# Forward pass of a conditioned transformer with recurrent, convolutional and attention mixers

A Trainium2 kernel in Tile, and a series of changes to it. Each change is traced through the code, then its result is given.

The kernel keeps the residual stream as eight fp32 tiles `xT` of 128 by 512, and holds the input of a projection as a high part `aH` and a low part `aL`, so that `mm3` forms a product from three matmuls. `mixer1` walks a list from `PLAN`, whose items project, run recurrent steps, gate, normalise and split; `even` and `odd` interleave attention units with the next projections through `pipe`, `stream` and `weave`. Weights arrive by DMA through `weights`, are split on ScalarE and VectorE, and rotate through the slots of `wp`, one load ahead of use in `ahead`. TensorE accumulates in PSUM, ScalarE and VectorE read it out, and dependencies are taken from the order in which the code reads and writes each tile.

## The kernel

This version passes the check below. Parts that the changes do not touch are left out, as marked.

~~~python
import math
from contextlib import ExitStack
from itertools import islice
import numpy as np
import concourse.bass as bass
import concourse.tile as tile
from concourse import mybir
F32 = mybir.dt.float32
F32R = mybir.dt.float32r
I32 = mybir.dt.int32
AF = mybir.ActivationFunctionType
ALU = mybir.AluOpType
AX = mybir.AxisListType
PSUM = bass.MemoryType.PSUM
D = 1024
KT = 8
T = 512
EPS = 1e-6
HID = 2816
HT = 22
HALF = 11
NEG = -1e30
CTX = (0, 256)
LAT = (256, 512)
ALL = (0, 512)
PV = {}
# ... lines 27 to 31 left out
NPV = _off
RV = {"bv": (0, 512), "bs": (512, 256), "slg": (768, 256), "slb": (1024, 256)}
NRV = 1280
# ... lines 35 to 37 left out
CS = {"ident": (0, 128), "mf": (128, 128), "mb": (256, 128)}
NCS = 384
CG = {"sel": (0, 512), "reset": (512, 512)}
NCG = 1024
GN = {(0, 0, 1): 0, (0, 1, 1): 1, (0, 0, 2): 2, (0, 1, 2): 3, "final": 4,
# ... lines 43 to 45 left out
LOW = 300
LOWC = 600
MPE = (4,)
HSB = 2
LOWN = 300
SMM = 0
STOP = 2
TAIL = 2
HEAD = 2
PTACT = True
MANUAL = False
LATE = 4
RATE = {"ev": 0.6, "evo": 1.5, "od": 1.8, "odo": 1.0, "odv": 5.0}
RS = 2
VN = 4
START = (5, 6)
PE_C = [1, 3, 4]
PACE = {"m1": 0.0, "w1": 4.0, "o": 0.5, "f00": 5.0, "d00": 4.0, "f01": 1.5, "d01": 1.0, "f10": 1.0, "d10": 1.0}
DO = lambda names: [("do", t) for t in names.split()]
PLAN = [DO("a0 g0") + [("low", LOWC, "conv", 0)] + DO("a1 g1") + [("low", LOWC, "conv", 1)] + DO("S0")
        + DO("k2 k3 q0 q1 q2 q3 V0 V1")
        + [("step", 0, 0, True, True, True)] + DO("u0") + [("step", 1, 1, True, True, True), ("work",)] + DO("u1") + [("sgu_norm",)]
        + [("step", 1, 0, False, True, True), ("work",)] + DO("o0") + [("step", 0, 1, False, True, True), ("conv_norm",), ("work",)] + DO("o1")
        + [("step", 2, 0, False, True, True), ("sgu_mix", 0), ("sgu_mix", 1), ("work",)]
        + DO("o2 o3") + [("low", LOW, "mods"), ("gate",), ("post", 1), ("post", 0), ("work",), ("step", 3, 1, False, True, True), ("split", CTX, range(KT)), ("work",)]
        + [("step", 3, 0, False, False, True), ("step", 2, 1, False, False, True), ("post", 3), ("post", 2), ("out",), ("split", LAT, range(KT))],
        DO("k2 k3 V0 V1") + [("step", 0, 0, True, True, False)] + DO("a0 g0") + [("conv", 0)] + [("step", 1, 1, True, True, False)] + DO("a1 g1")
        + [("step", 1, 0, False, True, False)] + DO("q0 q1") + [("step", 0, 1, False, True, False)] + DO("q2 q3") + [("conv", 1)]
        + [("step", 2, 0, False, True, True)] + DO("S0") + [("step", 3, 1, False, True, True)] + DO("u0 u1") + [("sgu_norm",)]
        + [("step", 3, 0, False, False, True), ("conv_norm",)] + DO("o0") + [("step", 2, 1, False, False, True), ("sgu_mix", 0), ("sgu_mix", 1)]
        + DO("o1 o2 o3") + [("split", LAT, range(4, KT)), ("gate",), ("post", 3), ("post", 2), ("early",), ("split", LAT, range(4))]]
EV = ["k", "v", "qa0", "qa1", "qb0", "qb1"]
OD = ["k0", "q0", "k1", "q1", "k2", "q2", "k3", "q3", "v0", "v1", "v2", "v3"]
class Net:
    def __init__(self, ctx, tc, i, o, dbg=None):
        self.tc, self.nc, self.i, self.o, self.dbg = tc, tc.nc, i, o, dbg or {}
        nc = self.nc
        self.glob = ctx.enter_context(tc.tile_pool(name="glob", bufs=1))
        self.wp = ctx.enter_context(tc.tile_pool(name="wp", bufs=3))
        self.mp = ctx.enter_context(tc.tile_pool(name="mp", bufs=2))
        self.np_ = ctx.enter_context(tc.tile_pool(name="np", bufs=2))
        self.ps = ctx.enter_context(tc.tile_pool(name="ps", bufs=3, space=PSUM))
# ... lines 88 to 93 left out
        self.cols = g.tile([128, 4 * KT], F32, name="cols")
        nc.sync.dma_start(out=self.cols, in_=i["ccol"])
        nc.scalar.activation(out=self.cols, in_=self.cols, func=AF.Silu)
        self.cst = g.tile([128, NCS], F32, name="cst")
        nc.sync.dma_start(out=self.cst, in_=i["cst"])
        self.ident = self.C("ident")
        self.gn = g.tile([128, 9, KT], F32, name="gn")
        nc.sync.dma_start(out=self.gn, in_=i["gn"])
        self.mb_t = g.tile([128, 4, 48], F32, name="modb")
        nc.sync.dma_start(out=self.mb_t, in_=i["modb"])
        self.cv = [None, None]
        self.xT = [g.tile([128, T], F32, name=f"xT{k}") for k in range(KT)]
        self.ones = g.tile([128, 128], F32, name="ones")
        nc.vector.memset(self.ones, 1.0)
        self.aH = [g.tile([128, T], F32R, name=f"aH{k}") for k in range(KT)]
        self.aL = [g.tile([128, T], F32R, name=f"aL{k}") for k in range(KT)]
# ... lines 110 to 112 left out
    def cvec(self, b, s):
        nc = self.nc
        t = self.cv[s] = self.mp.tile([128, D], F32, tag="cv", name=f"cv{b}{s}")
# ... lines 116 to 120 left out
    def mod_new(self, b, l):
        self.mod[b, l] = self.glob.tile([128, 2, 48], F32, name=f"mod{b}{l}")
        for w in (1, 2):
            self.modA[b, l, w] = self.glob.tile([128, 2, KT], F32, name=f"modA{b}{l}{w}")
# ... lines 125 to 128 left out
    def mod_tile(self, b, l, j, streams, w=None):
        nc = self.nc
        m = self.mod[b, l]
        if w is None:
            w = self.mp.tile([128, D], F32, tag="mw", bufs=2, name=f"mw{b}{l}{j}")
        nc.sync.dma_start(out=w, in_=self.i["modw"][b, l, j])
        for s in streams:
            junk = self.mp.tile([128, D], mybir.dt.bfloat16, tag="junk", bufs=1, name="junk")
# ... lines 137 to 164 left out
    def start(self):
        nc = self.nc
        with ExitStack() as ctx:
            mf = ctx.enter_context(self.tc.tile_pool(name="mf", bufs=4))
            pp = ctx.enter_context(self.tc.tile_pool(name="nps", bufs=1, space=PSUM))
            pc, pb, pr, pm = [pp.tile([128, T], F32, name=n) for n in ("npc", "npb", "pr", "pm")]
            self.cvec(0, 1)
            self.cvec(0, 0)
            acc = None
            for k in range(KT):
                nc.sync.dma_start(out=self.xT[k], in_=self.i["xT"][:, k, :])
                sq = mf.tile([128, T], F32, tag="sq", name="sq")
                nc.scalar.activation(out=sq, in_=self.xT[k], func=AF.Square)
                if acc is None:
                    acc = sq
                elif k < KT - 1:
                    a2 = mf.tile([128, T], F32, tag="sqa", name="sqa")
                    nc.vector.tensor_tensor(out=a2, in0=acc, in1=sq, op=ALU.add)
                    acc = a2
            def between(k):
                if k == RS:
                    self.rstd_rows([acc, sq], T, 1.0 / D, pc, pb)
                self.mod_tile(0, 0, k, (1, 0), mf.tile([128, D], F32, tag="mw", name=f"mw00{k}"))
                if k in START:
                    self.pre.append(self.weights(self.i["win1"][0][len(self.pre)]))
            self.mods_pe(1, lambda: mf.tile([128, D], F32, tag="mn", name="mn"), pr, pm, between)
            for s, cols in ((1, CTX), (0, LAT)):
                for k in range(KT):
                    self.apply(self.xT, k, cols, self.modA[0, 0, 1][:, s, k:k + 1], self.mod[0, 0][:, s, k:k + 1], pb[:, cols[0]:cols[1]])
    def mod_queue(self, b, l, tiles, streams):
        for j in tiles:
            self.bg.append((len(streams), lambda j=j: self.mod_tile(b, l, j, streams), (b, l, j // 8)))
    def work(self, n):
        self.credit = min(self.credit + n, 2.0 * n + 4.0)
        while self.bg and self.credit >= self.bg[0][0]:
# ... lines 200 to 210 left out
    def mvec(self, b, l, c, s):
        return self.mod[b, l][:, s, 8 * c:8 * c + 8]
    def rsq(self, x, n, scale, alone=False):
        nc = self.nc
        t_ = lambda nm: self.np_.tile([128, 8], F32, tag=nm, name=nm)[:, :n]
# ... lines 216 to 218 left out
        if alone and self.long is not None:
            self.tc.add_manual_dep(r.ins, self.long.name, mybir.DependencyInfo(mybir.DependencyClass.NoSync, mybir.DependencyReason.DATA),
# ... lines 221 to 228 left out
    def rstd_rows(self, sqs, n, scale, pc, pb):
# ... lines 230 to 236 left out
        dg = self.np_.tile([128, T], F32, tag="dg", bufs=1, name="dg")
# ... lines 238 to 240 left out
    def rstd(self, src, cols, pc, pb):
# ... lines 242 to 245 left out
        for k in range(KT):
            sq = self.np_.tile([128, 256], F32, tag="sq", bufs=3, name="sq")
# ... lines 248 to 252 left out
            else:
                a2 = self.np_.tile([128, 256], F32, tag="sqa", name="sqa")
# ... lines 255 to 257 left out
    def norm(self, src, cols, A, B, room=None):
# ... lines 259 to 261 left out
        with ExitStack() as ctx:
            if room is None:
                pp = ctx.enter_context(self.tc.tile_pool(name="nps", bufs=1, space=PSUM))
                room = lambda nm: pp.tile([128, T], F32, name=nm)
# ... lines 266 to 269 left out
    def apply(self, src, k, cols, a, b, pb):
        nc = self.nc
        c0, c1 = cols
        t = self.np_.tile([128, 256], F32, tag="xn", name="xn")[:, :c1 - c0]
# ... lines 274 to 276 left out
        self.fence = nc.vector.scalar_tensor_tensor(out=lo, in0=t, scalar=b, in1=hi, op0=ALU.add, op1=ALU.subtract).ins
    def split_plain(self, x, hi, lo):
        self.nc.scalar.copy(out=hi, in_=x)
        self.fence = self.nc.vector.tensor_tensor(out=lo, in0=x, in1=hi, op=ALU.subtract).ins
    def weights(self, src, n=1024):
# ... lines 282 to 285 left out
        raw = pool.tile([128, 1024], F32, tag="raw" + tg, name="raw", **kw)
        nc.sync.dma_start(out=raw[:, :n], in_=src)
        hi = pool.tile([128, 1024], F32R, tag="hi" + tg, name="whi", **kw)
        nc.scalar.copy(out=hi[:, :n], in_=raw[:, :n])
        lo = pool.tile([128, 1024], F32R, tag="lo" + tg, name="wlo", **kw)
        nc.vector.tensor_tensor(out=lo[:, :n], in0=raw[:, :n], in1=hi[:, :n], op=ALU.subtract)
        return hi, lo
    def more_weights(self, pool, n):
        self.wsrc = [(self.wp, "")] * 3 + [(pool, f"x{j}") for j in range(n)]
        self.wcount = 0
    def less_weights(self):
        self.wsrc = [(self.wp, "")]
    def mm3(self, out, wh, wl, xh, xl, start, stop):
        mm = self.nc.tensor.matmul
        mm(out=out, lhsT=wh, rhs=xh, start=start, stop=False)
        mm(out=out, lhsT=wh, rhs=xl, start=False, stop=False)
        mm(out=out, lhsT=wl, rhs=xh, start=False, stop=stop)
    def accA(self, outs, ws, xs, cols, first=True, last=True):
        c0, c1 = cols
        H, L = xs
        n = len(H)
        for k in range(n):
            q = slice(128 * k, 128 * k + 128)
            for out, w in zip(outs, ws):
                self.mm3(out, w[0][:, q], w[1][:, q], H[k][:, c0:c1], L[k][:, c0:c1], first and k == 0, last and k == n - 1)
    def accB(self, out, ws, t):
        for k in range(KT):
            w, q = ws[k // 4], slice(256 * (k % 4), 256 * (k % 4) + 256)
            xh, xl = self.aH[k][:, 128 * t:128 * t + 128], self.aL[k][:, 128 * t:128 * t + 128]
            self.mm3(out, xh, xl, w[0][:, q], w[1][:, q], k == 0, k == KT - 1)
    def mm_tile(self, name="mm"):
        return self.ps.tile([128, T], F32, tag="mm", name=name)
    @staticmethod
    def order(n, colsets, head, tail):
        if len(colsets) == 1:
            return [(j, colsets[0]) for j in range(n)]
# ... lines 322 to 325 left out
    def residual(self, j, ps, cols, gains):
        nc = self.nc
        c0, c1 = cols
        for s, (a, b) in ((1, CTX), (0, LAT)):
            a, b = max(a, c0), min(b, c1)
            if a < b:
# ... lines 332 to 334 left out
                self.fence = r.ins
    def part(self, p, w, ks, cols, first, last):
        c0, c1 = cols
        for n, k in enumerate(ks):
# ... lines 339 to 354 left out
    def ffn(self, gu, dn, colsets, gains, phase, after=None):
# ... lines 356 to 358 left out
        with self.tc.tile_pool(name="ffn", bufs=1) as fp:
# ... lines 360 to 363 left out
            for hf in range(2):
                tg = "" if both else str(hf) + "_"
                hH = [fp.tile([128, w_h], F32R, tag=f"hH{tg}{i}", name=f"hH{i}") for i in range(HALF)]
                hL = [fp.tile([128, w_h], F32R, tag=f"hL{tg}{i}", name=f"hL{i}") for i in range(HALF)]
                hs.append((hH, hL))
                ws = {}
                for i, cols in self.order(HALF, colsets, HEAD if hf == 0 else 0, 0):
# ... lines 371 to 381 left out
                    sg = fp.tile([128, T], F32, tag="sg", bufs=2, name="sg")
                    nc.scalar.activation(out=sg[:, :n], in_=pg[:, :n], func=AF.Silu)
                    h = fp.tile([128, T], F32, tag="hf", bufs=2, name="hf")
# ... lines 385 to 394 left out
    def down(self, dns, colsets, gains, hs, pace, skew, after=None):
# ... lines 396 to 399 left out
        for j, cols in (self.order(KT, colsets, 0, TAIL if skew else 0) if both else [(j, LAT) for j in range(KT)]):
            c0, c1 = cols if both else (0, 256)
            p = self.mm_tile("pd")
            for n, (q, a, b) in enumerate(todo):
                if (j, n) not in ws:
                    ws[j, n] = self.weights(dns[q][j][:, 128 * a:128 * b], 128 * (b - a))
                H, L = hs[q]
# ... lines 407 to 412 left out
    def mixer1(self, l, pace):
        nc, tc = self.nc, self.tc
        last = l == 1
        with ExitStack() as ctx:
            mx = ctx.enter_context(tc.tile_pool(name="mx", bufs=1))
            pp = ctx.enter_context(tc.tile_pool(name="pp", bufs=1, space=PSUM))
            pv = mx.tile([128, NPV], F32, name="pv")
            nc.sync.dma_start(out=pv, in_=self.i["pv1"][l])
            sel = mx.tile([128, 512], F32, name="sel")
            nc.sync.dma_start(out=sel, in_=self.i["cstg"][:, 0:512])
            rv = mx.tile([128, NRV], F32, name="rv")
            nc.sync.dma_start(out=rv, in_=self.i["rv1"][l:l + 1, :].to_broadcast([128, NRV]))
            sgb = mx.tile([128, 2, 128], F32, name="sgb")
            nc.sync.dma_start(out=sgb, in_=self.i["sgub"][l])
            sws = mx.tile([128, 4, 128], F32, name="sws")
            nc.sync.dma_start(out=sws, in_=self.i["sguw"][l])
            def V(name, j=0):
                return pv[:, PV[name][0] + j:PV[name][0] + j + 1]
            def R(name):
                return rv[:, RV[name][0]:RV[name][0] + RV[name][1]]
            def temp(name):
                return mx.tile([128, T], F32, tag="tmp", bufs=2, name=name)
            qT = mx.tile([128, 4, T], F32, name="qT")
            kT = mx.tile([128, 4, T], F32, name="kT")
            va = mx.tile([128, 4, 4, 129], F32, name="va")
            nc.vector.memset(va[:, :, :, 128:129], 1.0)
            so_ = mx.tile([128, 4, T], F32, name="so")
            so = [so_[:, h, :] for h in range(4)]
            u_ = mx.tile([128, 2, T], F32, name="uT")
            uT = [u_[:, h, :] for h in range(2)]
            vs = mx.tile([128, 4, 256], F32, name="vs")
            cv = [mx.tile([128, T], F32, name=f"cv{h}") for h in range(2)]
            pc = [mx.tile([128, 286], F32, name=f"pc{h}") for h in range(2)]
            px0 = mx.tile([128, 4, 94], F32, name="px0")
            px1 = mx.tile([128, 640], F32, name="px1")
# ... lines 448 to 455 left out
            RT = mx.tile([128, T], F32, name="RT")
            MW = mx.tile([128, T], F32, name="MW")
            cols = mx.tile([128, 4, 100], F32, name="cols")
            en = mx.tile([128, 4, 36], F32, name="en")
# ... lines 460 to 463 left out
            def interior(j):
                lat = px0[:, :, 15:79] if j == 0 else px1[:, 192:448].rearrange("p (r w) -> p r w", r=4)
                return pc[j][:, 15:271], lat
            def rows4(ap):
                return ap.rearrange("p (r w) -> p r w", r=4)
            def evac(t, p, cs, gt):
# ... lines 470 to 480 left out
                elif kind == "q":
                    nc.scalar.activation(out=qT[:, j, a0:a1], in_=p[:, :n], func=ident, bias=V("bq", j), scale=1.0)
                elif kind == "o":
                    nc.scalar.activation(out=so[j][:, a0:a1], in_=p[:, :n], func=ident, bias=V("bo", j), scale=1.0)
                elif kind == "u":
                    nc.scalar.activation(out=uT[j][:, a0:a1], in_=p[:, :n], func=ident, bias=V("bu", j), scale=1.0)
                elif kind == "a":
                    ic, il = interior(j)
                    if not last:
                        nc.scalar.activation(out=ic, in_=p[:, 0:256], func=ident, bias=V("ba", j), scale=1.0)
                    nc.scalar.activation(out=il, in_=rows4(p[:, n - 256:n]), func=ident, bias=V("ba", j), scale=1.0)
# ... lines 492 to 520 left out
            with tc.tile_pool(name="gp", bufs=1) as gp:
                G = gp.tile([36, T], F32, name="G")
                FG = gp.tile([36, T], F32, name="FG")
                reset = gp.tile([36, T], F32, name="reset")
# ... lines 525 to 533 left out
                tmp = gp.tile([36, T], F32, name="g_t")
# ... lines 535 to 540 left out
                bc = gp.tile([36, T], F32, name="bc")
# ... lines 542 to 546 left out
                d0 = gp.tile([36, T], F32, name="d0")
# ... lines 548 to 551 left out
                M = MW[0:36, :]
# ... lines 553 to 558 left out
                mi = gp.tile([36, 4], F32, name="mi")
# ... lines 560 to 566 left out
                for c in range(4):
                    p = self.ps.tile([128, T], F32, tag="aux", bufs=1, name="ptr")
# ... lines 569 to 571 left out
            tp = ctx.enter_context(tc.tile_pool(name="tp", bufs=1))
            Cst = [tp.tile([128, 4, 129], F32, name=f"Cst{d_}") for d_ in range(2)]
# ... lines 574 to 576 left out
            def big(name, bufs=2):
                return tp.tile([128, 4, 128], F32, tag=name, bufs=bufs, name=name)
            def step(c, d_, first, update, output):
# ... lines 580 to 582 left out
                def spread(r):
                    pb = pp.tile([128, 4, 128], F32, tag="bc", name="pb")
# ... lines 585 to 589 left out
                E = big("E")
# ... lines 591 to 595 left out
                if not first:
# ... lines 597 to 599 left out
                    dec = tp.tile([128, 4], F32, tag="dec", bufs=2, name="dec")
                    nc.vector.tensor_copy(out=dec, in_=wb[:, :, tl])
                if update:
                    p = self.ps.tile([128, T], F32, tag="aux", bufs=1, name="pkn")
# ... lines 604 to 608 left out
                if output:
                    if c not in sts:
                        sts.clear()
                        st = pp.tile([128, 4, 128], F32, tag="st", name="st")
# ... lines 613 to 619 left out
                    nm = pp.tile([128, 4, 256], F32, tag="nu", name="nm")
                    for h in range(4):
                        nc.tensor.matmul(out=nm[:, h, 0:129], lhsT=E[:, h, :], rhs=va[:, c, h, :], start=True, stop=first)
                        if not first:
                            nc.tensor.matmul(out=nm[:, h, 0:129], lhsT=wb[:, h, :], rhs=Cst[d_][:, h, :], start=False, stop=True)
                    den = tp.tile([128, 4], F32, tag="den", bufs=2, name="den")
                    nc.vector.scalar_tensor_tensor(out=den, in0=nm[:, :, 128], scalar=-1.0, in1=en[:, c, row:row + 4], op0=ALU.mult, op1=ALU.max)
                    nc.vector.tensor_tensor(out=den, in0=nm[:, :, 128], in1=den, op=ALU.max)
                    nc.vector.reciprocal(out=den, in_=den)
                    if c not in hs:
                        hs[c] = big("hs", HSB)
                        nc.vector.tensor_tensor(out=hs[c], in0=nm[:, :, 0:128],
# ... lines 632 to 636 left out
                if update:
                    U = pp.tile([128, 4, 256], F32, tag="nu", name="U")
# ... lines 639 to 646 left out
            def post(c):
# ... lines 648 to 650 left out
                ss = tp.tile([128, 4], F32, tag="pss", bufs=2, name="pss")
# ... lines 652 to 654 left out
                p = self.ps.tile([128, T], F32, tag="aux", bufs=1, name="pht")
# ... lines 656 to 675 left out
            def conv_norm():
                p = self.ps.tile([128, T], F32, tag="aux", bufs=1, name="pcm")
# ... lines 678 to 685 left out
                pc_ = self.ps.tile([128, T], F32, tag="aux", bufs=1, name="pcv")
                pb_ = pp.tile([128, T], F32, tag="bc", name="pcb")
                self.rstd_rows(sqs, n_x, 1.0 / 256.0, pc_, pb_)
                for ct in range(2):
                    nc.vector.tensor_tensor(out=cv[ct][:, c0:c1], in0=cv[ct][:, c0:c1], in1=pb_[:, :n_x], op=ALU.mult)
                    nc.scalar.activation(out=cv[ct][:, c0:c1], in_=cv[ct][:, c0:c1], func=AF.Silu, bias=V("clb", ct), scale=V("clg", ct))
            def gate():
                nc.scalar.activation(out=so_[:, :, c0:c1], in_=so_[:, :, c0:c1], func=AF.Sigmoid)
            def sgu_norm():
                for v in (vs[:, toks[0]:, :], u_[:, :, c0:c1]):
                    nc.scalar.activation(out=v, in_=v, func=AF.Gelu_apprx_tanh)
                mv = tp.tile([128, 4, 2], F32, name="mv")
                for t in toks:
                    st6 = tp.tile([128, 6], F32, tag="st6", bufs=2, name="st6")
# ... lines 700 to 708 left out
            def sgu_mix(ct):
                p = self.ps.tile([128, T], F32, tag="aux", bufs=1, name="psg")
# ... lines 711 to 720 left out
                nc.vector.tensor_tensor(out=uT[ct][:, c0:c1], in0=uT[ct][:, c0:c1], in1=y[:, :n_x], op=ALU.mult)
            def low(n, *item):
                with tc.high_priority(offset=-n):
                    f[item[0]](*item[1:])
            def mods():
                for c in MPE:
                    pr = self.mm_tile("pr")
                    self.mods_pe(c, lambda: self.mp.tile([128, D], F32, tag="mw", bufs=2, name="mn"), pr, pr)
            ys = so + uT + cv
            def split(cs, ks):
                for k in ks:
                    y = ys[k]
                    self.split_plain(y[:, cs[0]:cs[1]], self.aH[k][:, cs[0]:cs[1]], self.aL[k][:, cs[0]:cs[1]])
            def out():
                self.out_proj(self.i["wout"][0], CTX, (0, 0, 1), PACE["o"])
                self.layer_norm(0, 0, 2, CTX, lambda nm: pp.tile([128, T], F32, tag="bc" if nm == "npc" else "st", name=nm))
# ... lines 737 to 740 left out
    def rows2(self, mx):
        rows = mx.tile([128, NR2], F32, name="rows")
        self.nc.sync.dma_start(out=rows, in_=self.i["rv2"].to_broadcast([128, NR2]))
        self.rot = mx.tile([128, 256], F32, name="rot")
        self.nc.sync.dma_start(out=self.rot, in_=self.i["rot"])
        return rows
    def tables(self, mx, rows, names, tag, scale=1.0):
        nc = self.nc
        n = len(names)
        C = mx.tile([128, 2, n, 64], F32, name=f"tC{tag}")
        S = mx.tile([128, 2, n, 64], F32, name=f"tS{tag}")
        W = mx.tile([128, n, 64], F32, name=f"tW{tag}")
# ... lines 753 to 762 left out
        if n == 1:
            C, S, W = C.to_broadcast([128, 2, 4, 64]), S.to_broadcast([128, 2, 4, 64]), W.to_broadcast([128, 4, 64])
        return C, S, W.unsqueeze(1).to_broadcast([128, 2, 4, 64])
    def ahead(self, srcs):
        nxt = None
        for src in srcs:
            w, nxt = nxt, self.weights(src)
            if w is not None:
                yield w
        yield nxt
    def chunk(self, ws, toks, done):
        ps = [self.mm_tile("pin") for _ in toks[::2]]
        w = [next(ws), next(ws)]
        for sub in ((0, 2), (1, 3)) if len(toks) == 4 else ((0,), (1,)):
            for h in range(2):
                for n in sub:
                    t, out = toks[n], ps[n // 2][:, 256 * (n % 2):256 * (n % 2) + 256]
                    for k in range(4):
                        q = slice(256 * k, 256 * k + 256)
                        xh, xl = [a[4 * h + k][:, 128 * t:128 * t + 128] for a in (self.aH, self.aL)]
                        self.mm3(out, xh, xl, w[h][0][:, q], w[h][1][:, q], h == 0 and k == 0, h == 1 and k == 3)
                        if k % 2:
                            yield 0.64
        late = [done(toks[2 * n] // 2, p) for n, p in enumerate(ps)]
        self.late += [x for x in late if x]
    def fill_late(self, n):
        fs, self.late = self.late[:n], self.late[n:]
        for f in fs:
            for _ in f():
                yield 0.43
    def stream(self, *parts):
        for part in parts:
            n, had = 0, len(self.late)
            for c in part:
                yield c
                n += 1
                if n == LATE and had:
                    yield from self.fill_late(had)
            if had and n < LATE:
                yield from self.fill_late(had)
    def weave(self, main, fill, rate):
        debt = 0.0
        for c in main:
            debt += c * rate
            while debt > 0.0:
                d = next(fill, None)
                if d is None:
                    break
                debt -= d
    def drain(self, fill):
        for _ in fill:
            pass
    @staticmethod
    def pipe(units):
        seq = []
        for u in list(units) + [None] * 4:
            seq.append(u)
            for st, lag in ((0, 0), (1, 2), (2, 3), (3, 4)):
                if len(seq) > lag and seq[-1 - lag] is not None:
                    f, cost = seq[-1 - lag][st]
                    if f is not None:
                        f()
                        yield cost
    def qk(self, mx, pp, p, tab, rotate, kind, dst):
        nc = self.nc
        C, S, W = tab
        sq = mx.tile([128, 8, 64], F32, tag="q_sq", bufs=1, name="q_sq")
        nc.scalar.activation(out=sq, in_=p.rearrange("p (g d) -> p g d", d=64), func=AF.Square)
        ss = mx.tile([128, 8], F32, tag="q_ss", bufs=2, name="q_ss")
        nc.vector.tensor_reduce(out=ss, in_=sq, axis=AX.X, op=ALU.add)
        y = self.rsq(ss, 8, 1.0 / 64.0)
        t1 = mx.tile([128, 8, 64], F32, tag="q_t1", bufs=2, name="q_t1")
# ... lines 835 to 844 left out
        if kind == "q":
            st = mx.tile([128, 8, 2, 64], F32R, tag="q_st", bufs=2, name="q_st")
            nc.scalar.copy(out=st[:, :, 0, :], in_=t1)
            nc.vector.tensor_tensor(out=st[:, :, 1, :], in0=t1, in1=st[:, :, 0, :], op=ALU.subtract)
            def late():
                for t in range(2):
                    self.turned(pp, [st[:, 4 * t + h, :, :] for h in range(4)], dst[:, :, 128 * t:128 * t + 128])
# ... lines 852 to 854 left out
        for t in range(2):
            st = mx.tile([128, 4, 4, 64], F32R, tag="q_st", bufs=2, name="k_st")
# ... lines 857 to 859 left out
            nc.vector.tensor_tensor(out=st[:, :, 2:4, :], in0=twice, in1=st[:, :, 0:2, :], op=ALU.subtract)
        def late():
            for t in range(2):
                for e in range(2):
# ... lines 864 to 866 left out
    def turn_tile(self, pp, name):
        self.tcount = 1 - self.tcount
        if self.tcount:
            return pp.tile([128, 4, 128], F32, tag="pt", name=name)
        return self.ps.tile([128, T], F32, tag="aux", bufs=1, name=name).rearrange("p (h d) -> p h d", h=4)
# ... lines 872 to 877 left out
    def scores(self, pp, q, ks, n):
        self.scount += 1
        S = self.mm_tile("S") if SMM and self.scount % SMM == 0 else pp.tile([128, T], F32, tag="S", bufs=2, name="S")
# ... lines 881 to 884 left out
    def transposed(self, mx, pp, P, nk, on_act):
# ... lines 886 to 889 left out
        PT = mx.tile([128, 4, 128], F32, tag="P", bufs=5, name="PT")
        (nc.scalar.copy if on_act else nc.vector.tensor_copy)(out=PT[:, :nk, :], in_=pt[:, :nk, :])
        return PT
    def even(self):
        nc, tc = self.nc, self.tc
        with ExitStack() as ctx:
            mx = ctx.enter_context(tc.tile_pool(name="mx", bufs=1))
            pp = ctx.enter_context(tc.tile_pool(name="pp", bufs=1, space=PSUM))
# ... lines 898 to 902 left out
            nsink = mx.tile([128, 8], F32, name="nsink")
            nc.vector.tensor_scalar(out=nsink, in0=sink, scalar1=-1.0, scalar2=None, op0=ALU.mult)
            ks = [mx.tile([128, 4, T], F32R, name=f"ks{e}") for e in range(2)]
            vN = mx.tile([128, 4, 256], F32, name="vN")
            y32 = [mx.tile([128, T], F32, name=f"y32_{k}") for k in range(KT)]
# ... lines 908 to 911 left out
            def chunk(nme, toks):
                if nme[0] == "q" and nme not in qs:
                    qs[nme] = mx.tile([128, 4, T], F32R, tag="qs", bufs=2, name="qs")
                def done(pr, p):
                    sl = slice(256 * pr, 256 * pr + 256)
                    if nme == "v":
                        nc.scalar.copy(out=vN[:, 2 * pr:2 * pr + 2, :], in_=p.rearrange("p (t d) -> p t d", t=2))
                    elif nme == "k":
                        return self.qk(mx, pp, p, tabs["k"], pr == 1, "k", [k_[:, :, sl] for k_ in ks])
                    else:
                        return self.qk(mx, pp, p, tabs[nme[:2]], pr == 1, "q", qs[nme][:, :, sl])
                return self.chunk(ws, toks, done)
            mf, mb = self.C("mf"), self.C("mb")
            def units(g, t):
                nk = 2 if t < 2 else 4
                n = 128 * nk
                G = {}
                def unit(e):
                    h = 4 * g + e
                    U = {}
                    def first():
                        if e == 0:
                            G["sm"] = mx.tile([128, 4], F32, tag="sm", bufs=3, name="sm")
                            G["nm"] = mx.tile([128, 4], F32, tag="nmx", bufs=3, name="nmx")
                        S = self.scores(pp, qs[EV[2 + g]][:, e, 128 * t:128 * t + 128], [k_[:, g, :] for k_ in ks], n)
                        if g < 2 and t >= 2:
                            kc = 384 if t == 2 else 256
                            nc.vector.tensor_tensor(out=S[:, kc:kc + 128], in0=S[:, kc:kc + 128], in1=mb if t == 2 else mf, op=ALU.add)
                        m1 = G["nm"][:, e:e + 1]
                        nc.vector.tensor_reduce(out=m1, in_=S[:, :n], axis=AX.X, op=ALU.max, negate=True)
                        if g < 2:
                            nc.vector.tensor_tensor(out=m1, in0=m1, in1=nsink[:, h:h + 1], op=ALU.min)
                        U["P"] = mx.tile([128, T], F32, tag="P", bufs=5, name="P")
                        nc.scalar.activation(out=U["P"][:, :n], in_=S[:, :n], func=AF.Exp, bias=m1, scale=1.0,
                                             accum_out=G["sm"][:, e:e + 1])
                    def second():
                        U["PT"] = self.transposed(mx, pp, U["P"], nk, PTACT or e % 2)
                    def third():
                        if e == 0:
                            G["po"] = pp.tile([128, 4, 64], F32, tag="po", name="pov")
                        po = G["po"]
                        for kc in range(nk):
                            nc.tensor.matmul(out=po[:, e, :], lhsT=U["PT"][:, kc, :], rhs=vN[:, kc, 64 * g:64 * g + 64],
                                             start=kc == 0, stop=kc == nk - 1)
                        if e < 3:
                            return
                        sm = G["sm"]
                        if g < 2:
                            es = mx.tile([128, 4], F32, tag="es", bufs=2, name="es")
                            nc.vector.tensor_tensor(out=es, in0=G["nm"], in1=sink[:, 4 * g:4 * g + 4], op=ALU.add)
                            nc.scalar.activation(out=es, in_=es, func=AF.Exp)
                            nc.vector.tensor_tensor(out=sm, in0=sm, in1=es, op=ALU.add)
                        nc.vector.reciprocal(out=sm, in_=sm)
                        G["oN"] = mx.tile([128, 4, 64], F32, tag="oN", bufs=2, name="oN")
                        nc.vector.tensor_tensor(out=G["oN"], in0=po, in1=sm.unsqueeze(2).to_broadcast([128, 4, 64]), op=ALU.mult)
                    def fourth():
                        pt = self.turn_tile(pp, "pto")
                        for a in range(2):
                            nc.tensor.transpose(out=pt[:, a, :], in_=G["oN"][:, 2 * a:2 * a + 2, :].rearrange("p h d -> p (h d)"),
                                                identity=self.ident)
                            nc.scalar.copy(out=y32[2 * g + a][:, 128 * t:128 * t + 128], in_=pt[:, a, :])
                    return (first, 0.11 * nk), (second, 0.06 * nk), (third, 0.21 * nk), (fourth if e == 3 else None, 0.15)
                return [unit(e) for e in range(4)]
            def split(cols):
                c0, c1 = cols
                for k in range(KT):
                    self.split_plain(y32[k][:, c0:c1], self.aH[k][:, c0:c1], self.aL[k][:, c0:c1])
            with ExitStack() as man:
# ... lines 980 to 990 left out
                split(LAT)
                self.drain(fill)
                self.layer_norm(1, 0, 2, CTX, lambda nm: pp.tile([128, T], F32, tag="S", bufs=2, name=nm))
                self.drain(self.out_stream(ws, range(KT), LAT, (1, 0, 1)))
    def part_stream(self, p, w, ks, cols, first, last):
        for n in range(0, len(ks), 2):
            self.part(p, w, ks[n:n + 2], cols, first and n == 0, last and n == len(ks) - 2)
            yield 0.64
    def early_stream(self, ws, n, cols, ks):
        for _ in range(n):
            w, p = next(ws), self.mm_tile("po")
            yield from self.part_stream(p, w, ks, cols, True, False)
            self.begun.append((w, p, [k for k in range(KT) if k not in ks]))
    def out_stream(self, ws, js, cols, gains):
        gains = self.gains(gains)
        for j in js:
            w, p, ks = self.begun.pop(0) if self.begun else (next(ws), self.mm_tile("po"), range(KT))
            yield from self.part_stream(p, w, ks, cols, len(ks) == KT, True)
            self.residual(j, p, cols, gains)
    def odd(self):
        nc, tc = self.nc, self.tc
        lam_init = 0.8 - 0.6 * math.exp(-0.3 * 1)
        with ExitStack() as ctx:
            mx = ctx.enter_context(tc.tile_pool(name="mx", bufs=1))
            pp = ctx.enter_context(tc.tile_pool(name="pp", bufs=1, space=PSUM))
            rows = self.rows2(mx)
            tabs = {"k": self.tables(mx, rows, ("ok",), "k"), "q": self.tables(mx, rows, ("oq",), "q", 0.125)}
            lam = mx.tile([128, 2], F32, name="lam")
            lj = mx.tile([128, 64], F32, name="lj")
# ... lines 1020 to 1024 left out
            nlam = mx.tile([128, 1], F32, name="nlam")
            nc.vector.tensor_tensor(out=nlam, in0=lam[:, 1:2], in1=lam[:, 0:1], op=ALU.subtract)
            nc.vector.tensor_scalar(out=nlam, in0=nlam, scalar1=-lam_init, scalar2=None, op0=ALU.add)
            sub = mx.tile([128, 128], F32, name="sub")
            o, w_ = R2["sub"]
            nc.vector.tensor_scalar(out=sub, in0=rows[:, o:o + w_], scalar1=1.0 - lam_init, scalar2=None, op0=ALU.mult)
            y32 = [mx.tile([128, 256], F32, name=f"y32_{k}") for k in range(KT)]
            lim = float(np.finfo(np.float32).max) / 4096.0
            K = {}
            order = [("k", 0), ("q", 0)] + [x for j in range(1, 4) for x in (("v", j - 1), ("k", j), ("q", j))] + [("v", 3)]
            ws = self.ahead([self.i["win3"][2 * OD.index(f"{n}{j}") + e] for n, j in order for e in range(2)]
                            + [self.i["wout"][3][j] for j in range(KT)])
            def chunk(nme, j):
                sl = lambda pr: slice(256 * pr, 256 * pr + 256)
                if nme == "k":
                    ks = K["k", j] = [mx.tile([128, 4, T], F32R, tag=f"ks{e}", bufs=2 if e == 0 else 1, name=f"ks{e}") for e in range(2)]
                    return self.chunk(ws, (0, 1, 2, 3), lambda pr, p: self.qk(mx, pp, p, tabs["k"], pr == 1, "k", [k_[:, :, sl(pr)] for k_ in ks]))
                if nme == "q":
                    q = K["q", j] = mx.tile([128, 4, 256], F32R, tag="qs", bufs=1, name="qs")
                    return self.chunk(ws, (2, 3), lambda pr, p: self.qk(mx, pp, p, tabs["q"], True, "q", q))
                vN = K["v", j] = mx.tile([128, 4, 256], F32, tag="vN", bufs=2, name="vN")
                def done(pr, p):
                    nc.scalar.copy(out=vN[:, 2 * pr:2 * pr + 2, :], in_=p.rearrange("p (t d) -> p t d", t=2))
                return self.chunk(ws, (0, 1, 2, 3), done)
            def units(j, t):
                G = {}
                def unit(e):
                    U = {"P": []}
                    def first(a):
                        if a == 0:
                            U["sm"] = mx.tile([128, 2], F32, tag="sm", bufs=4, name="sm")
                            U["nm"] = mx.tile([128, 2], F32, tag="nmx", bufs=4, name="nmx")
                        S = self.scores(pp, K["q", j][:, 2 * e + a, 128 * t:128 * t + 128], [k_[:, 2 * e + a, :] for k_ in K["k", j]], T)
                        m1 = U["nm"][:, a:a + 1]
                        nc.vector.tensor_reduce(out=m1, in_=S, axis=AX.X, op=ALU.max, negate=True)
                        P = mx.tile([128, T], F32, tag="P", bufs=5, name="P")
                        nc.scalar.activation(out=P, in_=S, func=AF.Exp, bias=m1, scale=1.0, accum_out=U["sm"][:, a:a + 1])
                        U["P"].append(P)
                        if a == 0:
                            return
                        sm, Ps = U["sm"], U["P"]
                        nc.vector.reciprocal(out=sm, in_=sm)
                        nc.vector.tensor_tensor(out=sm[:, 1:2], in0=sm[:, 1:2], in1=nlam, op=ALU.mult)
                        nc.scalar.activation(out=Ps[0], in_=Ps[0], func=AF.Copy, scale=sm[:, 0:1])
                        nc.vector.scalar_tensor_tensor(out=Ps[0], in0=Ps[1], scalar=sm[:, 1:2], in1=Ps[0], op0=ALU.mult, op1=ALU.add)
                    def second():
                        U["PT"] = self.transposed(mx, pp, U["P"][0], 4, True)
                    def third():
                        if e == 0:
                            G["po"] = pp.tile([128, 2, 128], F32, tag="po", name="pov")
                        po, vN = G["po"], K["v", j]
                        for kc in range(4):
                            nc.tensor.matmul(out=po[:, e, :], lhsT=U["PT"][:, kc, :], rhs=vN[:, kc, 128 * e:128 * e + 128],
                                             start=kc == 0, stop=kc == 3)
                        if e == 0:
                            return
                        ab = mx.tile([128, 2, 128], F32, tag="ab", bufs=1, name="ab")
                        nc.scalar.activation(out=ab, in_=po, func=AF.Abs, scale=1.0 / 64.0)
                        nc.vector.tensor_scalar(out=ab, in0=ab, scalar1=2e19 / 64.0, scalar2=None, op0=ALU.min)
                        nc.scalar.activation(out=ab, in_=ab, func=AF.Square)
                        ss = mx.tile([128, 2], F32, tag="o_ss", bufs=2, name="o_ss")
                        nc.vector.tensor_reduce(out=ss, in_=ab, axis=AX.X, op=ALU.add)
                        ok = mx.tile([128, 2], F32, tag="o_ok", bufs=2, name="o_ok")
                        nc.vector.tensor_scalar(out=ok, in0=ss, scalar1=lim, scalar2=None, op0=ALU.is_le)
                        nc.vector.tensor_scalar(out=ss, in0=ss, scalar1=lim, scalar2=None, op0=ALU.min)
                        y = self.rsq(ss, 2, 32.0)
                        nc.vector.tensor_tensor(out=ok, in0=ok, in1=y, op=ALU.mult)
                        oN = G["oN"] = mx.tile([128, 2, 128], F32, tag="oN", bufs=2, name="oN")
                        nc.vector.tensor_tensor(out=oN, in0=po, in1=ok.unsqueeze(2).to_broadcast([128, 2, 128]), op=ALU.mult)
                        nc.vector.tensor_tensor(out=oN, in0=oN, in1=sub.unsqueeze(1).to_broadcast([128, 2, 128]), op=ALU.mult)
                    def fourth():
                        pt = self.turn_tile(pp, "pto")
                        for a in range(2):
                            nc.tensor.transpose(out=pt[:, a, :], in_=G["oN"][:, a, :], identity=self.ident)
                            nc.scalar.copy(out=y32[2 * j + a][:, 128 * t:128 * t + 128], in_=pt[:, a, :])
                    no = (None, 0.0)
                    return [((lambda: first(0)), 0.43), no, no, no], [((lambda: first(1)), 0.43), (second, 0.21), (third, 0.86), (fourth if e else None, 0.15)]
                return [x for e in range(2) for x in unit(e)]
            def split(ks):
                for k in ks:
                    self.split_plain(y32[k], self.aH[k][:, 256:512], self.aL[k][:, 256:512])
            with ExitStack() as man:
                if MANUAL:
                    man.enter_context(tc.manual_schedule(engines={mybir.EngineType.PE}))
                self.more_weights(mx, 1)
                self.drain(self.stream(*[chunk(n, 0) for n in "kq"]))
                for j in range(1, 5):
                    main = self.pipe(units(j - 1, 0) + units(j - 1, 1))
                    v = self.stream(chunk("v", j - 1))
                    while self.late:
                        next(v)
                    next(v)
                    self.weave(islice(main, VN), v, RATE["odv"])
                    self.drain(v)
                    if j < 4:
                        fill, rate = self.stream(*[chunk(n, j) for n in "kq"]), RATE["od"]
                    else:
                        split(range(6))
                        fill, rate = self.early_stream(ws, 3, LAT, range(6)), RATE["odo"]
                    self.weave(main, fill, rate)
                    self.drain(fill)
                split(range(6, KT))
                self.drain(self.out_stream(ws, range(KT), LAT, (1, 1, 1)))
            self.less_weights()
    def layer_norm(self, b, l, which, cols, room=None):
        sh = 0 if which == 1 else 3
        for c in (sh, sh + 1):
            self.need((b, l, c))
        s = 1 if cols == CTX else 0
        self.norm(self.xT, cols, self.modA[b, l, which][:, s, :], self.mvec(b, l, sh, s), room)
# ... lines 1135 to 1143 left out
    def dumpa(self, name):
        if name in self.dbg:
            for k in range(KT):
                for a in range(0, T, 256):
                    t = self.np_.tile([128, 256], F32, tag="xn", name="dbg")
                    self.nc.vector.tensor_tensor(out=t, in0=self.aH[k][:, a:a + 256], in1=self.aL[k][:, a:a + 256], op=ALU.add)
                    self.nc.sync.dma_start(out=self.dbg[name][:, k, a:a + 256], in_=t)
    def run(self, stop=None):
# ... lines 1152 to 1157 left out
        self.mod_queue(0, 0, [j for j in range(16, 40) if j // 8 not in MPE], (0, 1))
        self.mixer1(0, PACE["m1"])
        self.mod_queue(0, 0, range(40, 48), (0, 1))
        self.mod_queue(0, 1, range(0, 16), (0, 1))
        self.mod_queue(0, 1, range(16, 48), (0,))
        self.bg.append((0, lambda: self.cvecs(1), None))
# ... lines 1164 to 1184 left out
        with self.tc.tile_pool(name="nps", bufs=1, space=PSUM) as pp:
            pc = pp.tile([128, T], F32, name="npc")
            pb = pp.tile([128, T], F32, name="npb")
# ... lines 1188 to 1207 left out
def lay(inp):
# ... lines 1209 to 1242 left out
    cl = np.tile(np.arange(64, dtype=np.float32), rows)
# ... lines 1244 to 1251 left out
    Q, K, V, O, GT, SG, CV = 0, 512, 1024, 1536, 2048, 2064, 2576
# ... lines 1253 to 1311 left out
def kernel(**inputs):
# ... lines 1313 to 1316 left out
    for name, a in lay(inputs).items():
        arrays["in_" + name] = a
        i[name] = nc.dram_tensor("in_" + name, a.shape, mybir.dt.from_np(a.dtype), kind="ExternalInput").ap()
    o = {"out": nc.dram_tensor("out_0", (128, KT, 256), F32, kind="ExternalOutput").ap()}
# ... lines 1321 to 1326 left out
~~~

## The check

Each version is built for the chip and then run in the instruction-level simulator with its race detector on. The run must end, and the outputs must be finite and agree with the reference within bounds. A version can fail by a data race (a PSUM bank conflict among them), a semaphore race, a deadlock, NaN or inf, wrong values, a read of memory that it has not written, or a refusal by the build. The simulator fills memory that was never written with NaN and refuses most reads of bytes that still belong to an earlier tile. Tile gives a tile its slot at its first write; tiles of one tag take their slots in the order in which the code first writes them, while other ready work may be reordered; a deadlock over slots is found when the kernel is built.

## Change 1, to the kernel above

~~~diff
--- before.py
+++ after.py
@@ -64,16 +64,16 @@
 DO = lambda names: [("do", t) for t in names.split()]
 PLAN = [DO("a0 g0") + [("low", LOWC, "conv", 0)] + DO("a1 g1") + [("low", LOWC, "conv", 1)] + DO("S0")
         + DO("k2 k3 q0 q1 q2 q3 V0 V1")
-        + [("step", 0, 0, True, True, True)] + DO("u0") + [("step", 1, 1, True, True, True), ("work",)] + DO("u1") + [("sgu_norm",)]
+        + [("step", 0, 0, True, True, True)] + DO("u0") + [("step", 1, 1, True, True, True), ("sgu_norm",), ("work",)] + DO("u1")
         + [("step", 1, 0, False, True, True), ("work",)] + DO("o0") + [("step", 0, 1, False, True, True), ("conv_norm",), ("work",)] + DO("o1")
         + [("step", 2, 0, False, True, True), ("sgu_mix", 0), ("sgu_mix", 1), ("work",)]
-        + DO("o2 o3") + [("low", LOW, "mods"), ("gate",), ("post", 1), ("post", 0), ("work",), ("step", 3, 1, False, True, True), ("split", CTX, range(KT)), ("work",)]
+        + DO("o2 o3") + [("low", LOW, "mods"), ("post", 1), ("post", 0), ("work",), ("step", 3, 1, False, True, True), ("split", CTX, range(KT)), ("work",)]
         + [("step", 3, 0, False, False, True), ("step", 2, 1, False, False, True), ("post", 3), ("post", 2), ("out",), ("split", LAT, range(KT))],
         DO("k2 k3 V0 V1") + [("step", 0, 0, True, True, False)] + DO("a0 g0") + [("conv", 0)] + [("step", 1, 1, True, True, False)] + DO("a1 g1")
         + [("step", 1, 0, False, True, False)] + DO("q0 q1") + [("step", 0, 1, False, True, False)] + DO("q2 q3") + [("conv", 1)]
-        + [("step", 2, 0, False, True, True)] + DO("S0") + [("step", 3, 1, False, True, True)] + DO("u0 u1") + [("sgu_norm",)]
+        + [("step", 2, 0, False, True, True)] + DO("S0") + [("step", 3, 1, False, True, True), ("sgu_norm",)] + DO("u0 u1")
         + [("step", 3, 0, False, False, True), ("conv_norm",)] + DO("o0") + [("step", 2, 1, False, False, True), ("sgu_mix", 0), ("sgu_mix", 1)]
-        + DO("o1 o2 o3") + [("split", LAT, range(4, KT)), ("gate",), ("post", 3), ("post", 2), ("early",), ("split", LAT, range(4))]]
+        + DO("o1 o2 o3") + [("split", LAT, range(4, KT)), ("post", 3), ("post", 2), ("early",), ("split", LAT, range(4))]]
 EV = ["k", "v", "qa0", "qa1", "qb0", "qb1"]
 OD = ["k0", "q0", "k1", "q1", "k2", "q2", "k3", "q3", "v0", "v1", "v2", "v3"]
 class Net:
~~~

The change drops the `gate` item from both plans and moves `sgu_norm` ahead of the last `u` tiles, to right after the `step` on chunk 1 or chunk 3. Two things are to be checked: whether every element of `u_` that `sgu_norm` reads has been written by then, and whether `so_` passes through its sigmoid once before `post` uses it.

`sgu_norm` runs its GELU over `for v in (vs[:, toks[0]:, :], u_[:, :, c0:c1])`, and the second view spans both planes of `u_`, a `[128, 2, T]` tile. `evac` fills one plane per item, through `out=uT[j][:, a0:a1]`. The first plan now reads `DO("u0")`, the step on chunk 1, `sgu_norm`, `work`, and only then `DO("u1")`. When the GELU is issued, plane 0 is written and plane 1 is not. Dependencies follow code order, so the write from `u1` waits behind this read. In the second plan both planes come after it.

For `so_`, `evac` stores `func=ident` and the sigmoid stands in `gate`, which both plans drop, so `post` takes raw projections. That fault only bends values compared at the end. The read of `uT` is met first, ahead even of `DO("o0")`: it touches bytes that `u_` has not written. A chip would be harmed too, because `u1` later overwrites plane 1 without any GELU.

Verdict: it reads memory that it has not written, or goes out of bounds.

Result: the version read memory that it had not written, or went out of bounds.

~~~text
RuntimeError: Attempt to read data for sbuf tensor uT_390 (id: 131) accessed memory that's potentially conflicting with
  - mn_260 (line 190, 
~~~

## Change 2, to the kernel above

~~~diff
--- before.py
+++ after.py
@@ -481,9 +481,9 @@
                 elif kind == "q":
                     nc.scalar.activation(out=qT[:, j, a0:a1], in_=p[:, :n], func=ident, bias=V("bq", j), scale=1.0)
                 elif kind == "o":
-                    nc.scalar.activation(out=so[j][:, a0:a1], in_=p[:, :n], func=ident, bias=V("bo", j), scale=1.0)
+                    nc.scalar.activation(out=so[j][:, a0:a1], in_=p[:, :n], func=sig, bias=V("bo", j), scale=1.0)
                 elif kind == "u":
-                    nc.scalar.activation(out=uT[j][:, a0:a1], in_=p[:, :n], func=ident, bias=V("bu", j), scale=1.0)
+                    nc.scalar.activation(out=uT[j][:, a0:a1], in_=p[:, :n], func=AF.Gelu_apprx_tanh, bias=V("bu", j), scale=1.0)
                 elif kind == "a":
                     ic, il = interior(j)
                     if not last:
@@ -623,8 +623,8 @@
                         if not first:
                             nc.tensor.matmul(out=nm[:, h, 0:129], lhsT=wb[:, h, :], rhs=Cst[d_][:, h, :], start=False, stop=True)
                     den = tp.tile([128, 4], F32, tag="den", bufs=2, name="den")
-                    nc.vector.scalar_tensor_tensor(out=den, in0=nm[:, :, 128], scalar=-1.0, in1=en[:, c, row:row + 4], op0=ALU.mult, op1=ALU.max)
-                    nc.vector.tensor_tensor(out=den, in0=nm[:, :, 128], in1=den, op=ALU.max)
+                    nc.scalar.activation(out=den, in_=nm[:, :, 128], func=AF.Abs)
+                    nc.vector.tensor_tensor(out=den, in0=den, in1=en[:, c, row:row + 4], op=ALU.max)
                     nc.vector.reciprocal(out=den, in_=den)
                     if c not in hs:
                         hs[c] = big("hs", HSB)
@@ -1031,8 +1031,7 @@
             y32 = [mx.tile([128, 256], F32, name=f"y32_{k}") for k in range(KT)]
             lim = float(np.finfo(np.float32).max) / 4096.0
             K = {}
-            order = [("k", 0), ("q", 0)] + [x for j in range(1, 4) for x in (("v", j - 1), ("k", j), ("q", j))] + [("v", 3)]
-            ws = self.ahead([self.i["win3"][2 * OD.index(f"{n}{j}") + e] for n, j in order for e in range(2)]
+            ws = self.ahead([self.i["win3"][2 * OD.index(f"{n}{j}") + e] for j in range(4) for n in "kqv" for e in range(2)]
                             + [self.i["wout"][3][j] for j in range(KT)])
             def chunk(nme, j):
                 sl = lambda pr: slice(256 * pr, 256 * pr + 256)
@@ -1100,32 +1099,21 @@
                     no = (None, 0.0)
                     return [((lambda: first(0)), 0.43), no, no, no], [((lambda: first(1)), 0.43), (second, 0.21), (third, 0.86), (fourth if e else None, 0.15)]
                 return [x for e in range(2) for x in unit(e)]
-            def split(ks):
-                for k in ks:
-                    self.split_plain(y32[k], self.aH[k][:, 256:512], self.aL[k][:, 256:512])
             with ExitStack() as man:
                 if MANUAL:
                     man.enter_context(tc.manual_schedule(engines={mybir.EngineType.PE}))
-                self.more_weights(mx, 1)
-                self.drain(self.stream(*[chunk(n, 0) for n in "kq"]))
+                self.drain(self.stream(*[chunk(n, 0) for n in "kqv"]))
                 for j in range(1, 5):
                     main = self.pipe(units(j - 1, 0) + units(j - 1, 1))
-                    v = self.stream(chunk("v", j - 1))
-                    while self.late:
-                        next(v)
-                    next(v)
-                    self.weave(islice(main, VN), v, RATE["odv"])
-                    self.drain(v)
                     if j < 4:
-                        fill, rate = self.stream(*[chunk(n, j) for n in "kq"]), RATE["od"]
+                        fill = self.stream(*[chunk(n, j) for n in "kqv"])
+                        self.weave(main, fill, RATE["od"])
+                        self.drain(fill)
                     else:
-                        split(range(6))
-                        fill, rate = self.early_stream(ws, 3, LAT, range(6)), RATE["odo"]
-                    self.weave(main, fill, rate)
-                    self.drain(fill)
-                split(range(6, KT))
+                        self.drain(main)
+                for k in range(KT):
+                    self.split_plain(y32[k], self.aH[k][:, 256:512], self.aL[k][:, 256:512])
                 self.drain(self.out_stream(ws, range(KT), LAT, (1, 1, 1)))
-            self.less_weights()
     def layer_norm(self, b, l, which, cols, room=None):
         sh = 0 if which == 1 else 3
         for c in (sh, sh + 1):
~~~

The change applies sigmoid and GELU in `evac`, takes `den`'s absolute value on ScalarE, and gives `odd` a plain k, q, v order without early output or extra weight slots. Two things are to be checked: whether `so_` and `u_` each pass through their activation exactly once, and whether the slots of `wp` suffice for the weights that `chunk` holds and `ahead` prefetches.

`evac` now writes `so[j]` with `func=sig` and `uT[j]` with `func=AF.Gelu_apprx_tanh`. Both plans still hold `("gate",)` after `o3` and `("sgu_norm",)` after `u1`. `gate` runs `func=AF.Sigmoid` in place over `so_[:, :, c0:c1]`, and `sgu_norm` runs the GELU in place over `u_[:, :, c0:c1]`. Each element is thus transformed twice. A projection of 0 should give a gate of 0.5 and gives sigmoid(0.5), 0.622; every gate is squeezed into 0.5 to 0.731. A `u` of 1 should become 0.841 and becomes 0.673.

The weight slots hold: `chunk` keeps two weights and `ahead` one prefetched, three against `bufs=3` of `wp`, and the next load comes after the previous chunk's matmuls are issued. The new source order k, q, v matches the `chunk` calls. The new `den`, the larger of |nm| and `en`, equals the old one. Nothing stalls, but `ys = so + uT + cv` carries doubly activated data into the output projection, so the values are wrong.

Verdict: it gives wrong values.

Result: the version gave wrong values.

~~~text
output 0 (1, 256, 1024): relative error 8.773e-01 (under 2e-2 is asked for); farthest at (0, 211, 920): -111.02519989013672 for 17.00619125366211
~~~

## Change 3, to the kernel above

~~~diff
--- before.py
+++ after.py
@@ -1,6 +1,5 @@
 import math
 from contextlib import ExitStack
-from itertools import islice
 import numpy as np
 import concourse.bass as bass
 import concourse.tile as tile
@@ -55,9 +54,8 @@
 PTACT = True
 MANUAL = False
 LATE = 4
-RATE = {"ev": 0.6, "evo": 1.5, "od": 1.8, "odo": 1.0, "odv": 5.0}
+RATE = {"ev": 0.6, "evo": 1.5, "od": 1.8}
 RS = 2
-VN = 4
 START = (5, 6)
 PE_C = [1, 3, 4]
 PACE = {"m1": 0.0, "w1": 4.0, "o": 0.5, "f00": 5.0, "d00": 4.0, "f01": 1.5, "d01": 1.0, "f10": 1.0, "d10": 1.0}
@@ -67,7 +65,7 @@
         + [("step", 0, 0, True, True, True)] + DO("u0") + [("step", 1, 1, True, True, True), ("work",)] + DO("u1") + [("sgu_norm",)]
         + [("step", 1, 0, False, True, True), ("work",)] + DO("o0") + [("step", 0, 1, False, True, True), ("conv_norm",), ("work",)] + DO("o1")
         + [("step", 2, 0, False, True, True), ("sgu_mix", 0), ("sgu_mix", 1), ("work",)]
-        + DO("o2 o3") + [("low", LOW, "mods"), ("gate",), ("post", 1), ("post", 0), ("work",), ("step", 3, 1, False, True, True), ("split", CTX, range(KT)), ("work",)]
+        + DO("o2 o3") + [("low", LOW, "mods"), ("post", 1), ("post", 0), ("work",), ("step", 3, 1, False, True, True), ("split", CTX, range(KT)), ("work",)]
         + [("step", 3, 0, False, False, True), ("step", 2, 1, False, False, True), ("post", 3), ("post", 2), ("out",), ("split", LAT, range(KT))],
         DO("k2 k3 V0 V1") + [("step", 0, 0, True, True, False)] + DO("a0 g0") + [("conv", 0)] + [("step", 1, 1, True, True, False)] + DO("a1 g1")
         + [("step", 1, 0, False, True, False)] + DO("q0 q1") + [("step", 0, 1, False, True, False)] + DO("q2 q3") + [("conv", 1)]
@@ -992,20 +990,17 @@
                 self.drain(fill)
                 self.layer_norm(1, 0, 2, CTX, lambda nm: pp.tile([128, T], F32, tag="S", bufs=2, name=nm))
                 self.drain(self.out_stream(ws, range(KT), LAT, (1, 0, 1)))
-    def part_stream(self, p, w, ks, cols, first, last):
-        for n in range(0, len(ks), 2):
-            self.part(p, w, ks[n:n + 2], cols, first and n == 0, last and n == len(ks) - 2)
-            yield 0.64
-    def early_stream(self, ws, n, cols, ks):
-        for _ in range(n):
-            w, p = next(ws), self.mm_tile("po")
-            yield from self.part_stream(p, w, ks, cols, True, False)
-            self.begun.append((w, p, [k for k in range(KT) if k not in ks]))
     def out_stream(self, ws, js, cols, gains):
+        n = cols[1] - cols[0]
         gains = self.gains(gains)
         for j in js:
-            w, p, ks = self.begun.pop(0) if self.begun else (next(ws), self.mm_tile("po"), range(KT))
-            yield from self.part_stream(p, w, ks, cols, len(ks) == KT, True)
+            p = self.mm_tile("po")
+            w = next(ws)
+            for k in range(KT):
+                q = slice(128 * k, 128 * k + 128)
+                self.mm3(p[:, :n], w[0][:, q], w[1][:, q], self.aH[k][:, cols[0]:cols[1]], self.aL[k][:, cols[0]:cols[1]], k == 0, k == KT - 1)
+                if k % 2:
+                    yield 0.64
             self.residual(j, p, cols, gains)
     def odd(self):
         nc, tc = self.nc, self.tc
@@ -1031,8 +1026,7 @@
             y32 = [mx.tile([128, 256], F32, name=f"y32_{k}") for k in range(KT)]
             lim = float(np.finfo(np.float32).max) / 4096.0
             K = {}
-            order = [("k", 0), ("q", 0)] + [x for j in range(1, 4) for x in (("v", j - 1), ("k", j), ("q", j))] + [("v", 3)]
-            ws = self.ahead([self.i["win3"][2 * OD.index(f"{n}{j}") + e] for n, j in order for e in range(2)]
+            ws = self.ahead([self.i["win3"][2 * OD.index(f"{n}{j}") + e] for j in range(4) for n in "kqv" for e in range(2)]
                             + [self.i["wout"][3][j] for j in range(KT)])
             def chunk(nme, j):
                 sl = lambda pr: slice(256 * pr, 256 * pr + 256)
@@ -1100,32 +1094,21 @@
                     no = (None, 0.0)
                     return [((lambda: first(0)), 0.43), no, no, no], [((lambda: first(1)), 0.43), (second, 0.21), (third, 0.86), (fourth if e else None, 0.15)]
                 return [x for e in range(2) for x in unit(e)]
-            def split(ks):
-                for k in ks:
-                    self.split_plain(y32[k], self.aH[k][:, 256:512], self.aL[k][:, 256:512])
             with ExitStack() as man:
                 if MANUAL:
                     man.enter_context(tc.manual_schedule(engines={mybir.EngineType.PE}))
-                self.more_weights(mx, 1)
-                self.drain(self.stream(*[chunk(n, 0) for n in "kq"]))
+                self.drain(self.stream(*[chunk(n, 0) for n in "kqv"]))
                 for j in range(1, 5):
                     main = self.pipe(units(j - 1, 0) + units(j - 1, 1))
-                    v = self.stream(chunk("v", j - 1))
-                    while self.late:
-                        next(v)
-                    next(v)
-                    self.weave(islice(main, VN), v, RATE["odv"])
-                    self.drain(v)
                     if j < 4:
-                        fill, rate = self.stream(*[chunk(n, j) for n in "kq"]), RATE["od"]
+                        fill = self.stream(*[chunk(n, j) for n in "kqv"])
+                        self.weave(main, fill, RATE["od"])
+                        self.drain(fill)
                     else:
-                        split(range(6))
-                        fill, rate = self.early_stream(ws, 3, LAT, range(6)), RATE["odo"]
-                    self.weave(main, fill, rate)
-                    self.drain(fill)
-                split(range(6, KT))
+                        self.drain(main)
+                for k in range(KT):
+                    self.split_plain(y32[k], self.aH[k][:, 256:512], self.aL[k][:, 256:512])
                 self.drain(self.out_stream(ws, range(KT), LAT, (1, 1, 1)))
-            self.less_weights()
     def layer_norm(self, b, l, which, cols, room=None):
         sh = 0 if which == 1 else 3
         for c in (sh, sh + 1):
~~~

The change removes `gate` from the first plan, folds `part_stream` into `out_stream`, deletes `early_stream`, and gives `odd` a plain k, q, v order. Two things are to be checked: whether every user of `out_stream` works without `begun` and the deleted functions, and whether layer 0's `so_` passes through its sigmoid before `post` uses it.

The new `out_stream` takes one `mm_tile` and one `next(ws)` per `j`, and issues eight `mm3` calls, 24 matmuls, into `p[:, :n]` with `n` 256, starting at `k == 0` and stopping at `k == KT - 1`. The Trainium skill's page "PSUM — Partial Sum Buffer" puts 512 fp32 in a bank, so each sum stays inside one. The callers printed in `even` and `odd` just drain the generator, and `odd` loses its `early_stream` call with the function. Its source order k, q, v matches its `chunk` calls.

`evac` stores an `o` projection with `func=ident`. The sigmoid is the line in `gate`, `out=so_[:, :, c0:c1]` with `func=AF.Sigmoid`. The first plan now goes from `DO("o2 o3")` and `mods` straight to `("post", 1)`, while the second keeps `("gate",)`. In layer 0 a projection of -3 therefore gates by -3 in place of 0.047. `split` passes `ys = so + uT + cv` into `aH` and `aL`, the projection adds it to `xT`, and every later layer builds on it: wrong values, with no error raised.

Verdict: it gives wrong values.

Result: the version gave wrong values.

~~~text
output 0 (1, 256, 1024): relative error 1.369e+00 (under 2e-2 is asked for); farthest at (0, 242, 454): 70.36450958251953 for -112.37992858886719
~~~

## Change 4, to the kernel above

~~~diff
--- before.py
+++ after.py
@@ -1,6 +1,5 @@
 import math
 from contextlib import ExitStack
-from itertools import islice
 import numpy as np
 import concourse.bass as bass
 import concourse.tile as tile
@@ -55,9 +54,8 @@
 PTACT = True
 MANUAL = False
 LATE = 4
-RATE = {"ev": 0.6, "evo": 1.5, "od": 1.8, "odo": 1.0, "odv": 5.0}
+RATE = {"ev": 0.6, "evo": 1.5, "od": 1.8, "odo": 1.0}
 RS = 2
-VN = 4
 START = (5, 6)
 PE_C = [1, 3, 4]
 PACE = {"m1": 0.0, "w1": 4.0, "o": 0.5, "f00": 5.0, "d00": 4.0, "f01": 1.5, "d01": 1.0, "f10": 1.0, "d10": 1.0}
@@ -1031,8 +1029,7 @@
             y32 = [mx.tile([128, 256], F32, name=f"y32_{k}") for k in range(KT)]
             lim = float(np.finfo(np.float32).max) / 4096.0
             K = {}
-            order = [("k", 0), ("q", 0)] + [x for j in range(1, 4) for x in (("v", j - 1), ("k", j), ("q", j))] + [("v", 3)]
-            ws = self.ahead([self.i["win3"][2 * OD.index(f"{n}{j}") + e] for n, j in order for e in range(2)]
+            ws = self.ahead([self.i["win3"][2 * OD.index(f"{n}{j}") + e] for j in range(4) for n in "kqv" for e in range(2)]
                             + [self.i["wout"][3][j] for j in range(KT)])
             def chunk(nme, j):
                 sl = lambda pr: slice(256 * pr, 256 * pr + 256)
@@ -1107,22 +1104,18 @@
                 if MANUAL:
                     man.enter_context(tc.manual_schedule(engines={mybir.EngineType.PE}))
                 self.more_weights(mx, 1)
-                self.drain(self.stream(*[chunk(n, 0) for n in "kq"]))
+                self.drain(self.stream(*[chunk(n, 0) for n in "kqv"]))
                 for j in range(1, 5):
                     main = self.pipe(units(j - 1, 0) + units(j - 1, 1))
-                    v = self.stream(chunk("v", j - 1))
-                    while self.late:
-                        next(v)
-                    next(v)
-                    self.weave(islice(main, VN), v, RATE["odv"])
-                    self.drain(v)
                     if j < 4:
-                        fill, rate = self.stream(*[chunk(n, j) for n in "kq"]), RATE["od"]
+                        fill = self.stream(*[chunk(n, j) for n in "kqv"])
+                        self.weave(main, fill, RATE["od"])
+                        self.drain(fill)
                     else:
                         split(range(6))
-                        fill, rate = self.early_stream(ws, 3, LAT, range(6)), RATE["odo"]
-                    self.weave(main, fill, rate)
-                    self.drain(fill)
+                        fill = self.early_stream(ws, 3, LAT, range(6))
+                        self.weave(main, fill, RATE["odo"])
+                        self.drain(fill)
                 split(range(6, KT))
                 self.drain(self.out_stream(ws, range(KT), LAT, (1, 1, 1)))
             self.less_weights()
~~~

The change makes `odd` stream k, q and v together for each `j`, one step ahead of the units, and keeps `early_stream` and the extra weight slots. Two things are to be checked: whether reads of the old `qs` and `ks1` precede the first write of their single-slot successors, and whether the `late` work of each `j` is emitted before `units` for that `j` reads its results.

In `weave`, `main` charges 0.43 per `first`, 0.21 per `second` and 0.86 per `third`, times `RATE["od"]`, 1.8. Before its eighth and last `first` it has charged seven, two and two of these, 5.15, which buys 9.27 of fill. The k chunk alone yields 16 times 0.64, 10.24, before its `done`, and four q yields more pass before `fill_late` runs. So the last `scores` reads of the old `qs` and `ks1` are issued before their successors are written, and each single slot is freed by reads already issued.

The k chunk leaves two closures in `self.late`, emitted after four q yields; q leaves one, emitted after four v yields; v's `done` returns None. `self.drain(fill)` empties this stream before the next `main` is built, so `units` finds finished `ks`, `qs` and `vN`. At `j` 4, `early_stream` keeps three weights and `ahead` a fourth, against three `wp` entries plus `more_weights(mx, 1)`, and its three `mm` tiles fit `bufs=3`.

Verdict: it passes the check.

Result: the version passed the check.

## Change 5, on top of change 4

~~~diff
--- before.py
+++ after.py
@@ -1,5 +1,6 @@
 import math
 from contextlib import ExitStack
+from itertools import islice
 import numpy as np
 import concourse.bass as bass
 import concourse.tile as tile
@@ -54,8 +55,9 @@
 PTACT = True
 MANUAL = False
 LATE = 4
-RATE = {"ev": 0.6, "evo": 1.5, "od": 1.8, "odo": 1.0}
+RATE = {"ev": 0.6, "evo": 1.5, "od": 1.8, "odo": 1.0, "odv": 5.0}
 RS = 2
+VN = 4
 START = (5, 6)
 PE_C = [1, 3, 4]
 PACE = {"m1": 0.0, "w1": 4.0, "o": 0.5, "f00": 5.0, "d00": 4.0, "f01": 1.5, "d01": 1.0, "f10": 1.0, "d10": 1.0}
@@ -1029,7 +1031,8 @@
             y32 = [mx.tile([128, 256], F32, name=f"y32_{k}") for k in range(KT)]
             lim = float(np.finfo(np.float32).max) / 4096.0
             K = {}
-            ws = self.ahead([self.i["win3"][2 * OD.index(f"{n}{j}") + e] for j in range(4) for n in "kqv" for e in range(2)]
+            order = [("k", 0), ("q", 0)] + [x for j in range(1, 4) for x in (("v", j - 1), ("k", j), ("q", j))] + [("v", 3)]
+            ws = self.ahead([self.i["win3"][2 * OD.index(f"{n}{j}") + e] for n, j in order for e in range(2)]
                             + [self.i["wout"][3][j] for j in range(KT)])
             def chunk(nme, j):
                 sl = lambda pr: slice(256 * pr, 256 * pr + 256)
@@ -1103,7 +1106,6 @@
             with ExitStack() as man:
                 if MANUAL:
                     man.enter_context(tc.manual_schedule(engines={mybir.EngineType.PE}))
-                self.more_weights(mx, 1)
                 self.drain(self.stream(*[chunk(n, 0) for n in "kqv"]))
                 for j in range(1, 5):
                     main = self.pipe(units(j - 1, 0) + units(j - 1, 1))
@@ -1112,13 +1114,10 @@
                         self.weave(main, fill, RATE["od"])
                         self.drain(fill)
                     else:
-                        split(range(6))
-                        fill = self.early_stream(ws, 3, LAT, range(6))
-                        self.weave(main, fill, RATE["odo"])
-                        self.drain(fill)
-                split(range(6, KT))
+                        self.drain(main)
+                for k in range(KT):
+                    self.split_plain(y32[k], self.aH[k][:, 256:512], self.aL[k][:, 256:512])
                 self.drain(self.out_stream(ws, range(KT), LAT, (1, 1, 1)))
-            self.less_weights()
     def layer_norm(self, b, l, which, cols, room=None):
         sh = 0 if which == 1 else 3
         for c in (sh, sh + 1):
@@ -1148,7 +1147,7 @@
             for l in range(2):
                 self.mod_new(b, l)
         self.start()
-        self.mod_queue(0, 0, [j for j in range(16, 40) if j // 8 not in MPE], (0, 1))
+        self.mod_queue(0, 0, range(16, 32), (0, 1))
         self.mixer1(0, PACE["m1"])
         self.mod_queue(0, 0, range(40, 48), (0, 1))
         self.mod_queue(0, 1, range(0, 16), (0, 1))
~~~

The change restores the `order` list and unused constants, drops the extra weight slots and early output in `odd`, and queues modulation tiles by `range(16, 32)`. Two things are to be checked: whether `order` lists weights in the sequence in which the `chunk` calls consume them, and whether `range(16, 32)` together with `mods` produces each needed column of `mod[0, 0]` once.

The list `order` expands to k0, q0, v0, k1, q1, v1, k2, q2, v2, k3, q3, v3. `stream` finishes one part before starting the next, so the `chunk` calls for "kqv" at `j` 0 to 3 take their two `next(ws)` each in that same sequence: 24 sources, then the eight of `wout`.

For `mod[0, 0]`, `start` makes columns 0 to 7 by `mod_tile(0, 0, k, ...)` and 8 to 15 by `mods_pe(1, ...)`. `range(16, 32)` queues 16 to 31, `mods` takes `MPE = (4,)`, which by `8 * c:8 * c + 8` is 32 to 39, and the next queue is `range(40, 48)`. All 48 columns come up once.

Without the extra slots, `chunk` holds two weights and `ahead` one, which fills `bufs=3` of `wp`; the next load comes only after the earlier chunk's matmuls are issued. `self.drain(main)` issues the last `fourth` before `split_plain` reads `y32`, and `out_stream` follows with `aH` and `aL` complete.

Verdict: it passes the check.

Result: the version passed the check.
